# A change to a kernel

A Trainium2 kernel in raw Bass. Each change is traced through the code before it is run; then its result is given, and at the end why.

## The inputs

From the reference program:

~~~python
D_MODEL = 1024
BATCH = 1
SEQ = 1024
DEPTH = 1
HEAD_DIM = 64
NSA_HEADS = D_MODEL // (2 * HEAD_DIM)
FOX_HEADS = D_MODEL // (2 * HEAD_DIM)
NSA_KV_HEADS = max(1, NSA_HEADS // 4)
NSA_HPG = NSA_HEADS // NSA_KV_HEADS
NSA_WIDTH = NSA_HEADS * HEAD_DIM
FOX_WIDTH = FOX_HEADS * HEAD_DIM
MIX_WIDTH = NSA_WIDTH + FOX_WIDTH
KV_WIDTH = NSA_KV_HEADS * HEAD_DIM
CMP_BLOCK = 32
CMP_STRIDE = 16
CMP_HIDDEN = 2 * HEAD_DIM
SEL_BLOCK = 64
N_SELECT = 16
WINDOW = 512
NSA_Q_BLOCK = 64
FOX_Q_BLOCK = 128
ROPE_THETA = 500000.0
ROPE_DIM = HEAD_DIM // 4
N_GROUPS = 4
EXPERTS_PER_GROUP = 4
N_EXPERTS = N_GROUPS * EXPERTS_PER_GROUP
TOP_K_IN_GROUP = 2
D_EXPERT = D_MODEL // 2
PLE_DIM = 256
EPS = 1e-6
NEG_INF = -1e30
FORCE_BONUS = 1e4
IN_SPLITS = (NSA_WIDTH, KV_WIDTH, KV_WIDTH, KV_WIDTH, KV_WIDTH, KV_WIDTH, KV_WIDTH,
             3 * NSA_HEADS, FOX_WIDTH, FOX_WIDTH, FOX_WIDTH, FOX_HEADS)
IN_COLS = sum(IN_SPLITS)
kernel_name = 'hymba_nsa_fox_hmoe_layer'
~~~

The reference program's inputs, by name, type and shape:

~~~text
x: float32 [1, 1024, 1024]
p: float32 [1, 1, 1024, 256]
positions: int32 [1, 1024]
g_mix: float32 [1, 1024]
w_in: float32 [1, 1024, 2848]
b_nsa_gate: float32 [1, 24]
b_forget: float32 [1, 8]
pe_cmp_k: float32 [1, 32, 64]
w_cmp_k1: float32 [1, 2048, 128]
w_cmp_k2: float32 [1, 128, 64]
pe_cmp_v: float32 [1, 32, 64]
w_cmp_v1: float32 [1, 2048, 128]
w_cmp_v2: float32 [1, 128, 64]
beta_nsa: float32 [1, 512]
beta_fox: float32 [1, 512]
w_out: float32 [1, 1024, 1024]
g_ffn: float32 [1, 1024]
w_group: float32 [1, 1024, 4]
b_group: float32 [1, 4]
w_router: float32 [1, 1024, 16]
b_router: float32 [1, 16]
w_gate_e: float32 [1, 16, 1024, 512]
w_up_e: float32 [1, 16, 1024, 512]
w_down_e: float32 [1, 16, 512, 1024]
g_ple: float32 [1, 1024]
w_ple_gate: float32 [1, 1024, 1024]
b_ple_gate: float32 [1, 1024]
w_ple_proj: float32 [1, 256, 1024]
g_final: float32 [1024]
~~~

## The kernel

This version passes the check below. Parts that the changes do not touch are left out, as marked.

~~~python
from contextlib import ExitStack
import numpy as np
import concourse.bass as bass
from concourse import mybir
F32 = mybir.dt.float32
F32R = mybir.dt.float32r
BF16 = mybir.dt.bfloat16
I32 = mybir.dt.int32
U32 = mybir.dt.uint32
ALU = mybir.AluOpType
ACT = mybir.ActivationFunctionType
X = mybir.AxisListType.X
P = 128
D = 1024
S = 1024
KD = D // P
NT = S // P
HD = 64
NH = 8
GROUPS = 2
SCALE = HD ** -0.5
CMP_BLOCK, CMP_STRIDE = 32, 16
N_CMP = (S - CMP_BLOCK) // CMP_STRIDE + 1
# ... lines 24 to 33 left out
TILES = (2 * S) // P + NE - 1
FEWEST = (2 * S) // P
SLOTS = (TILES + 1) * P
ROPE_HALF = HD // 8
# ... lines 38 to 46 left out
def constants():
# ... lines 48 to 51 left out
    for h in (0, HD):
# ... lines 53 to 66 left out
    rope = (a % HD) < 2 * ROPE_HALF
# ... lines 68 to 76 left out
class Tally:
    def __init__(self, sem, base=0):
        self.sem, self.base, self.n = sem, base, 0
    def inc(self, ins):
        ins.then_inc(self.sem, 1)
        self.n += 1
    def wait(self, eng):
        eng.wait_ge(self.sem, self.base + self.n)
# ... lines 85 to 88 left out
def wait_alone(eng, sem, value, passed):
    eng.wait_ge(sem, value)
    eng.sem_inc(passed, 1)
# ... lines 92 to 103 left out
    def sb(self, name, shape, dt=F32):
        return self.ctx.enter_context(self.nc.sbuf_tensor(f"{self.name}_{name}", shape, dt))
    def ps(self, name, shape, dt=F32):
        return self.ctx.enter_context(self.nc.psum_tensor(f"{self.name}_{name}", shape, dt))
    def sem(self, name):
        self.sems.append(self.nc.alloc_semaphore(f"{self.name}_{name}"))
        return self.sems[-1]
    def block(self):
        return self.nc.Block()
def stage_project(nc, a, K, T):
# ... lines 114 to 116 left out
    with Scope(nc, "prj") as sc:
# ... lines 118 to 120 left out
        hT_hi = sc.sb("hT_hi", [P, KD, S], F32R)
        hT_lo = sc.sb("hT_lo", [P, KD, S], F32R)
# ... lines 123 to 125 left out
        feat = sc.sb("feat", [P, 2, S])
        turn = sc.sb("turn", [P, S // 2])
# ... lines 128 to 136 left out
        ang, whole, over, ang_c = (K["vb"][:, 2 * n:2 * n + 2, :].rearrange("p a n -> p (a n)") for n in range(4))
        pos, turns = (K["vsw"][:].rearrange("p a n -> p (a n)")[:, n * S:(n + 1) * S].bitcast(I32) for n in range(2))
# ... lines 139 to 166 left out
        with sc.block() as block:
            @block.sync
            def _(sp):
# ... lines 170 to 172 left out
                for t in range(1, NT):
# ... lines 174 to 179 left out
                    if t == 3:
                        sp.dma_start(pos, a["positions"].to_broadcast((P, S))).then_inc(pos_in, 16)
# ... lines 182 to 186 left out
                with sp.Fori(0, NFIX // 2) as i:
                    for s in range(2):
                        sp.wait_ge(split_hi, i * 2 + (NFIX + s - 1))
                        sp.wait_ge(split_lo, i * 2 + (NFIX + s - 1))
                        sp.dma_start(w_raw[:, s, :, :],
                                     w_d[:, :, bass.ds(i * (2 * P) + (C_QB + s * P), P)]).then_inc(w_in_[s], 16)
# ... lines 193 to 201 left out
            def _(pool):
# ... lines 203 to 210 left out
                with pool.Fori(0, NFIX // 2) as i:
                    for s in range(2):
                        pool.wait_ge(evac, i * 4 + (2 * NFIX + 2 * s + 2))
                        pool.dma_start(T["feat"][bass.ds(i * 2 + (NFIX + s), 1)].rearrange("a p n -> p (a n)"),
# ... lines 215 to 218 left out
            def _(act):
# ... lines 220 to 228 left out
                for t in range(NT):
                    if t + 1 < NT:
                        norm(t + 1)
                    for h in range(2):
                        act.wait_ge(turned, 2 * t + h + 1)
                        nc.scalar.activation(hT_hi[:, 4 * h:4 * h + 4, t * P:(t + 1) * P],
                                             ps_x[:, h, :].rearrange("p (k n) -> p k n", k=4),
                                             ACT.Copy).then_inc(up_hi, 1)
                def split(n, s):
                    act.wait_ge(w_in_[s], n[0])
                    act.wait_ge(product, n[1])
                    nc.scalar.activation(w_hi[:, s], w_raw[:, s], ACT.Copy).then_inc(split_hi, 1)
                def copy_out(s, h, product_at, stored_at, kept=None, scale=1.0):
# ... lines 242 to 245 left out
                    nc.scalar.activation(out[:, h * 512:(h + 1) * 512], ps_w[:, h, :], ACT.Copy,
                                         scale=scale).then_inc(evac, 1)
                for s in range(2):
                    act.wait_ge(w_in_[s], 16)
                    nc.scalar.activation(w_hi[:, s], w_raw[:, s], ACT.Copy).then_inc(split_hi, 1)
# ... lines 251 to 271 left out
                for n in range(3):
# ... lines 273 to 276 left out
                    nc.scalar.activation(v_hi[:, :, 0:w], v_raw[:, :, 0:w], ACT.Copy).then_inc(vs_hi, 1)
            @block.vector
            def _(dve):
                own = Tally(own_dve)
                dve.wait_ge(gain_in, 16)
                def norm(t):
# ... lines 283 to 286 left out
                    own.inc(nc.vector.reciprocal(rstd[:, t:t + 1], rstd[:, NT + t:NT + t + 1]))
# ... lines 288 to 310 left out
                def step(ins):
                    steps.inc(ins)
# ... lines 313 to 332 left out
                steps.inc(nc.vector.tensor_copy(K["maskb"][:], c[:, K_DIAG:K_DIAG + (2 + NT) * P]))
                steps.inc(nc.vector.tensor_copy(K["identb"][:], c[:, K_ID:K_ID + P]))
# ... lines 335 to 340 left out
                for n, (_, _, rope) in enumerate(FIXED):
                    if rope:
                        for h in range(2):
# ... lines 344 to 348 left out
                            own.inc(nc.vector.tensor_tensor(f, f, cos_t[:, h * 512:(h + 1) * 512], ALU.mult))
# ... lines 350 to 364 left out
                for n in range(3):
                    w = sum(x[1] for x in VCH[n])
                    for t in range(NT):
                        dve.wait_ge(v_product, n * NT + t + 1)
                        out = K["vb"][:, t, n * 256:(n + 1) * 256] if n < 2 else K["vsw"][:, t, 0:w]
# ... lines 370 to 427 left out
def stage_compress(nc, a, K, T):
    with Scope(nc, "cmp") as sc:
        PAIRS = CMP_BLOCK // 2
        N_WIN = S // CMP_STRIDE + 1
        tok = sc.sb("tok", [P, 2, GROUPS, S + CMP_BLOCK])
        w1 = sc.sb("w1", [P, 2, PAIRS, P])
        w2 = sc.sb("w2", [P, 2, HD])
        pe_rows = sc.sb("pe_rows", [PAIRS, 2, 2 * HD])
# ... lines 436 to 440 left out
        fT = sc.sb("fT", [NH, S])
        fe = sc.sb("fe", [NH, S])
        ones = sc.sb("ones", [NH, S])
        cum = sc.sb("cum", [NH, S])
        bf = sc.sb("bf", [NH, 1])
        cum_hi = sc.sb("cum_hi", [NH, S], F32R)
        cum_lo = sc.sb("cum_lo", [NH, S], F32R)
# ... lines 448 to 466 left out
        with sc.block() as block:
            @block.sync
            def _(sp):
                for kv, pe_ in enumerate(("pe_cmp_k", "pe_cmp_v")):
                    sp.dma_start(pe_rows[:, kv, :], a[pe_][0].rearrange("(m h) d -> m (h d)", h=2)).then_inc(pe_in, 16)
                for g in range(GROUPS):
                    for h in range(2):
                        sp.dma_start(tok[h * HD:(h + 1) * HD, :, g, 0:S - h],
                                     K["tokT"][g * HD:(g + 1) * HD, :, h:S]).then_inc(tok_in, 16)
# ... lines 476 to 478 left out
                for g in range(GROUPS):
                    for half in range(2):
                        sp.dma_start(kc_dup[half * HD:(half + 1) * HD, g, :],
                                     kc[g * HD:(g + 1) * HD, :]).then_inc(dup_in, 16)
# ... lines 483 to 487 left out
            def _(pe):
# ... lines 489 to 507 left out
                for g in range(GROUPS):
                    last = nc.tensor.matmul(ps_k[g * HD:(g + 1) * HD, 0:N_CMP], w2[:, 0, :], hid[:, g, 0:N_CMP],
                                            start=True, stop=True)
                last.then_inc(k_made, 1)
                for g in range(GROUPS):
                    last = nc.tensor.matmul(ps_b[0:N_CMP, 256 + g * HD:256 + (g + 1) * HD], hid[:, 2 + g, 0:N_CMP],
# ... lines 514 to 532 left out
                    nc.scalar.activation(hid[:, 2 * kv:2 * kv + 2, 0:N_CMP], hid_of(kv)[:, :, 0:N_CMP], ACT.Sigmoid,
                                         bias=bias[:, kv:kv + 1]).then_inc(hid_sig, 1)
            @block.vector
            def _(dve):
                own = Tally(own_dve)
                def step(ins):
                    own.inc(ins)
                    own.wait(dve)
                own.inc(nc.vector.memset(ones[:], 1.0))
                own.inc(nc.vector.memset(K["vc"][:], 0.0))
                own.inc(nc.vector.memset(K["kc_raw"][:], 0.0))
                own.inc(nc.vector.memset(kc[:], 0.0))
                dve.wait_ge(pe_turned, 1)
                for g in range(GROUPS):
                    nc.vector.tensor_copy(tok[:, :, g, S:S + CMP_BLOCK - 1:2],
                                          ps_b[:, 0:2 * PAIRS].rearrange("p (a j) -> p a j", a=2)).then_inc(pe_copied, 1)
                dve.wait_ge(small_in, 48)
                dve.wait_ge(f_turned, 1)
                step(nc.vector.tensor_scalar(fT[:], ps_f[0:NH, :], bf[:, 0:1], None, ALU.add))
                step(nc.vector.tensor_scalar(fe[:], fT[:], -1.0, None, ALU.mult))
                step(nc.vector.tensor_tensor(fe[:], fe[:], fT[:], ALU.min))
                nc.vector.tensor_scalar(fT[:], fT[:], 0.0, None, ALU.min).then_inc(fe_made, 1)
                dve.wait_ge(gate_in, 16)
                nc.vector.tensor_tensor(K["gate"][:], K["vsw"][:, :, 256:280],
                                        bg[:].unsqueeze(1).to_broadcast((P, NT, 3 * NH)),
                                        ALU.add).then_inc(gate_in, 1)
                dve.wait_ge(g_exp, 1)
                step(nc.vector.tensor_scalar(K["gate"][:], K["gate"][:], 1.0, None, ALU.add))
                step(nc.vector.reciprocal(K["gate"][:], K["gate"][:]))
                dve.wait_ge(f_ln, 1)
                dve.wait_ge(fe_made, 1)
                step(nc.vector.tensor_tensor(fT[:], fT[:], fe[:], ALU.subtract))
                step(nc.vector.tensor_tensor_scan(cum[:], ones[:], fT[:], 0.0, ALU.mult, ALU.add))
                step(nc.vector.tensor_copy(cum_hi[:], cum[:]))
                nc.vector.tensor_tensor(cum_lo[:], cum[:], cum_hi[:].bitcast(F32), ALU.subtract).then_inc(cum_made, 1)
                dve.wait_ge(hid_made, 2)
                nc.vector.tensor_copy(bias[:], ps_h[:, :, N_WIN - 1]).then_inc(bias_copied, 1)
                dve.wait_ge(bias_copied, 1)
                for kv in range(2):
                    dve.wait_ge(hid_sig, kv + 1)
                    h = hid[:, 2 * kv:2 * kv + 2, 0:N_CMP]
                    nc.vector.scalar_tensor_tensor(h, hid_of(kv)[:, :, 0:N_CMP], bias[:, kv:kv + 1], h, ALU.add,
                                                   ALU.mult).then_inc(hid_act, 1)
                dve.wait_ge(k_made, 1)
                nc.vector.tensor_copy(kc[:, 0:N_CMP], ps_k[:, 0:N_CMP]).then_inc(k_copied, 1)
                dve.wait_ge(k_copied, 1)
                dve.wait_ge(v_made, 1)
                step(nc.vector.tensor_copy(K["vc"][0:N_CMP, :, :],
                                           ps_b[0:N_CMP, 256:384].rearrange("p (g d) -> p g d", g=GROUPS)))
                dve.wait_ge(k_rotated, 1)
                ends = slice(CMP_BLOCK - 1, CMP_BLOCK + CMP_STRIDE * (N_CMP - 1), CMP_STRIDE)
                step(nc.vector.tensor_tensor(kc_turn[:, 0:N_CMP], ps_k[:, 256:256 + N_CMP], K["sin"][:, ends], ALU.mult))
                step(nc.vector.tensor_tensor(kc[:, 0:N_CMP], kc[:, 0:N_CMP], K["cos"][:, ends], ALU.mult))
                nc.vector.tensor_tensor(kc[:, 0:N_CMP], kc[:, 0:N_CMP], kc_turn[:, 0:N_CMP], ALU.add
                                        ).then_inc(k_roped, 1)
                dve.wait_ge(dup_in, 64)
                step(nc.vector.tensor_copy(K["kc_raw"][:, :, 0:64], kc_dup[:]))
                step(nc.vector.tensor_copy(K["kc_hi"][:], K["kc_raw"][:]))
                step(nc.vector.tensor_tensor(K["kc_lo"][:], K["kc_raw"][:], K["kc_hi"][:].bitcast(F32), ALU.subtract))
class Soft:
    def __init__(self, at, blocks, gate):
        self.at, self.blocks, self.gate = at, blocks, gate
def attention_steps(sparse):
    steps = []
    for qt in range(NT):
        full = [("k", kt, "diag" if kt == qt else None) for kt in range(qt + 1)]
        steps.append((qt, full, [Soft(0, [("v", kt) for kt in range(qt + 1)], 1)]))
        if sparse:
            lo = max(0, qt - WB)
            near = [("w", kt, "diag" if kt == qt else "far" if kt == qt - WB else None) for kt in range(lo, qt + 1)]
            steps.append((qt, near + [("c", 0, ("cmp", qt))],
                          [Soft(0, [("vw", kt) for kt in range(lo, qt + 1)], 2), Soft(len(near), [("vc", 0)], 0)]))
    return steps
def stage_attention(nc, K, T, sparse):
    name = "nsa" if sparse else "fox"
# ... lines 608 to 614 stand in the diff
        k_lo = [sc.sb(f"k_lo{s}", [P, S], F32R) for s in range(NK)]
        if sparse:
            w_hi = [sc.sb(f"w_hi{s}", [P, S], F32R) for s in range(NK)]
            w_lo = [sc.sb(f"w_lo{s}", [P, S], F32R) for s in range(NK)]
            gate_h = [sc.sb(f"gate_h{s}", [P, NT, 3]) for s in range(2)]
        else:
            v_h = [sc.sb(f"v_h{s}", [P, NT, HD]) for s in range(2)]
            cum_k = [sc.sb(f"cum_k{s}", [P, S], F32R) for s in range(2)]
            sel2 = sc.sb("sel2", [P, P], F32R)
        prob = sc.sb("prob", [P, 2, S])
        probT = sc.sb("probT", [P, 4, 4, P])
        o_h = [sc.sb(f"o_h{s}", [P, NT, HD]) for s in range(2)]
        mx = sc.sb("mx", [P, 2, 2])
        sums = sc.sb("sums", [P, 4, 2])
        wt = sc.sb("wt", [P, 4, 2])
        ps_s = sc.ps("ps_s", [P, 2, 1024])
        ps_t = sc.ps("ps_t", [P, 2, 512])
# ... lines 632 to 639 stand in the diff
        passed, q_rounded, head_part = sc.sem("passed"), sc.sem("q_rounded"), sc.sem("head_part")
        q_bytes = 32 if sparse else 64
        pv_group, own_pool, own_dve, k_rounded = (
            sc.sem(n) for n in ("pv_group", "own_pool", "own_dve", "k_rounded"))
        k_ready = [sc.sem(f"k_ready{g}") for g in range(GROUPS)]
        k_rounded1 = sc.sem("k_rounded1")
        def at(softs, i):
            return slice(len(softs) - 1 - i, len(softs) - i)
        one = attention_steps(sparse)
        steps = [(s, *x) for s in range(2) for x in one]
        N = len(steps)
        groups = []
        for n, (s, qt, cols, softs) in enumerate(steps):
            for b in range(0, len(cols), 4):
                groups.append((n, b, min(4, len(cols) - b)))
        NGR = len(groups)
        assert NGR % 2 == 0
        first_group = [min(i for i, g in enumerate(groups) if g[0] == n) for n in range(N)] + [NGR]
        TURNS = NH // 2
        runs = [(0, 0, 2), (1, 2, 4)] if sparse else [(None, 0, TURNS)]
        head0 = 0 if sparse else NH
        def feat_rows(row, half):
            return T["feat"][row, half * HD:(half + 1) * HD, :]
        with sc.block() as block:
            @block.sync
            def _(sp):
                def load_raw(s, it):
                    for row0, dst in ((0 if sparse else 8, q_raw[s]),) + (() if sparse else ((12, k_raw[s]),)):
                        row = T["feat"][bass.ds(it + row0, 1)].rearrange("a p n -> p (a n)")
                        for half in range(2):
                            sp.dma_start(dst[half * HD:(half + 1) * HD, :],
                                         row[s * HD:(s + 1) * HD, :]).then_inc(q_in[s], 16)
                def load_cum(s, it):
                    sp.dma_start(cum_k[s][0:2, :].bitcast(F32),
                                 T["cum"][bass.ds(it * 2 + s, 1)].rearrange("a b n -> (a b) n")).then_inc(k_in[s], 16)
                def load_keys(w, g):
                    if w:
                        sp.wait_ge(k_ready[g], 1)
                    for half in range(2):
                        sp.dma_start(k_raw[g][half * HD:(half + 1) * HD, :], feat_rows(6 + w, g)).then_inc(k_in[g], 16)
                if sparse:
                    load_keys(0, 0)
                for s in range(2):
                    load_raw(s, 0)
                if sparse:
                    for w, g in ((1, 0), (0, 1), (1, 1)):
                        load_keys(w, g)
                if not sparse:
                    sp.wait_ge(own_dve, 3)
                    for s in range(2):
                        load_cum(s, 0)
                with sp.Fori(1, TURNS) as it:
                    for s in range(2):
                        sp.wait_ge(head_ready[s], it)
                        load_raw(s, it)
                    if not sparse:
                        for s in range(2):
                            sp.wait_ge(head_done[s], it)
                            load_cum(s, it)
            @block.gpsimd
# ... lines 700 to 712 stand in the diff
                        own.inc(nc.gpsimd.tensor_copy(k_hi[s][:], k_raw[s][:]))
# ... lines 714 to 724 stand in the diff
                                          o_h[s][:]).then_inc(o_kept[s], 1)
                if sparse:
                    for w, (hi, lo) in enumerate(((k_hi, k_lo), (w_hi, w_lo))):
                        pool.wait_ge(k_in[1], 32 * (w + 1))
                        nc.gpsimd.tensor_copy(hi[1][:], k_raw[1][:]).then_inc(k_rounded1, 1)
                        pool.wait_ge(k_rounded1, w + 1)
                        nc.gpsimd.tensor_tensor(lo[1][:], k_raw[1][:], hi[1][:].bitcast(F32),
# ... lines 732 to 740 stand in the diff
            def turns(eng, body):
                for g, a0, a1 in runs:
                    with eng.Fori(a0, a1) as it:
                        body(g, it)
            @block.tensor
            def _(pe):
                ident = K["c"][:, K_ID:K_ID + P]
                if not sparse:
                    pe.wait_ge(own_dve, 3)
                def scores(g, it, n):
                    s, qt, cols, softs = steps[n]
                    if n % len(one) == 0:
                        pe.wait_ge(head_ready[s], it + 1)
                        if sparse:
                            pe.wait_ge(k_ready[g], 1)
                        else:
                            pe.wait_ge(k_in[s], it * 16 + 16)
                    if sparse and n == 1:
                        pe.wait_ge(k_ready[g], 2)
                    pe.wait_ge(expd, it * N + (n - 1 if n >= 2 else 0) + 1)
                    q = q_st[s][:, qt * P:(qt + 1) * P]
                    pieces, b = [], 0
                    while b < len(cols):
                        e = b + 1
                        while e < len(cols) and e % 4 and cols[e][0] == cols[b][0]:
                            e += 1
                        pieces.append((b, e))
                        b = e
                    started = set()
                    for i, (b, e) in enumerate(pieces):
                        src, kt, _ = cols[b]
                        out = ps_s[:, n % 2, b * P:e * P]
                        ks = slice(kt * P, (kt + e - b) * P)
                        kk = g if sparse else s
                        if src == "k":
                            parts = (k_hi[kk][:, ks], k_lo[kk][:, ks])
                        elif src == "w":
                            parts = (w_hi[kk][:, ks], w_lo[kk][:, ks])
                        else:
                            parts = (K["kc_hi"][:, kk, :], K["kc_lo"][:, kk, :])
                        bank = b // 4
                        masks = [(j, cols[j][2]) for j in range(b, e) if cols[j][2]]
                        lastpiece = i + 1 == len(pieces) or pieces[i + 1][0] // 4 != bank
                        last = nc.tensor.matmul(out, q, parts[0], start=bank not in started, stop=False,
                                                skip_group_check=True)
                        started.add(bank)
                        last = nc.tensor.matmul(out, q, parts[1], start=False,
                                                stop=lastpiece and not masks and sparse, skip_group_check=True)
                        if not sparse:
                            last = nc.tensor.matmul(out, sel2[:], cum_k[s][:, ks], start=False,
                                                    stop=lastpiece and not masks, skip_group_check=True)
                        for m, (j, kind) in enumerate(masks):
                            col = 0 if kind == "diag" else P if kind == "far" else (2 + kind[1]) * P
                            last = nc.tensor.matmul(ps_s[:, n % 2, j * P:(j + 1) * P], K["identb"][:],
                                                    K["maskb"][:, col:col + P], start=False,
                                                    stop=lastpiece and m == len(masks) - 1, skip_group_check=True)
                    last.then_inc(scored, 1)
                def turn_group(g, it, gr):
                    n, b, w = groups[gr]
                    pe.wait_ge(evac[gr % 2], it * (NGR // 2) + (gr // 2) + 1)
                    for j in range(w):
                        last = nc.tensor.transpose(ps_t[:, gr % 2, j * P:(j + 1) * P],
                                                   prob[:, n % 2, (b + j) * P:(b + j + 1) * P], ident)
                    last.then_inc(turned, 1)
                def values(g, it, gr):
# ... lines 806 to 811 stand in the diff
                        blk = b + j
                        i = max(k for k, so in enumerate(softs) if so.at <= blk)
                        src, kt = softs[i].blocks[blk - softs[i].at]
                        if src == "v":
                            val = K["vsw"][:, kt, g * HD:(g + 1) * HD] if sparse else v_h[s][:, kt, :]
                        elif src == "vw":
                            val = K["vsw"][:, kt, 128 + g * HD:128 + (g + 1) * HD]
                        else:
                            val = K["vc"][:, g, :]
                        last = nc.tensor.matmul(ps_o[:, n % 2, i * HD:(i + 1) * HD], probT[:, gr % 4, j, :], val,
                                                start=(blk == 0), stop=(blk == softs[i].at + len(softs[i].blocks) - 1),
                                                skip_group_check=True)
                    last.then_inc(pv_group, 1)
                def body(g, it):
                    scores(g, it, 0)
                    scores(g, it, 1)
                    for n in range(N + 1):
                        if n < N:
                            pe.wait_ge(expd, it * N + (n + 2))
                            for gr in range(first_group[n], first_group[n + 1]):
                                turn_group(g, it, gr)
                        if n + 2 < N:
                            scores(g, it, n + 2)
                        if n:
                            for gr in range(first_group[n - 1], first_group[n]):
                                values(g, it, gr)
                        if n and n % len(one) == 0:
                            pe.wait_ge(pv_group, it * NGR + first_group[n])
                            pe.sem_inc(head_done[steps[n - 1][0]], 1)
                turns(pe, body)
            def copy_group(eng, it, gr, copy):
                n, b, w = groups[gr]
                eng.wait_ge(turned, it * NGR + (gr + 1))
                if gr >= 4:
                    eng.wait_ge(pv_group, it * NGR + (gr - 3))
                copy(probT[:, gr % 4, 0:w, :], ps_t[:, gr % 2, 0:w * P].rearrange("p (j n) -> p j n", n=P)
                     ).then_inc(evac[gr % 2], 1)
            @block.scalar
            def _(act):
                act.sem_inc(expd, 1)
                act.sem_inc(evac[1], 1)
                def keys(w):
                    act.wait_ge(k_in[0], 32 * (w + 1))
                    nc.scalar.activation((w_hi if w else k_hi)[0][:], k_raw[0][:], ACT.Copy).then_inc(k_rounded, 1)
                def first_head(s):
# ... lines 857 to 866 stand in the diff
                    keys(1)
                    first_head(1)
                else:
                    first_head(0)
                    first_head(1)
                def exps(it, n):
                    s, qt, cols, softs = steps[n]
                    act.wait_ge(maxed, it * N + (n + 1))
                    if n >= 2:
                        act.wait_ge(turned, it * NGR + first_group[n - 1])
                    for i, so in enumerate(softs):
                        r = slice(so.at * P, (so.at + len(so.blocks)) * P)
                        last = nc.scalar.activation(prob[:, n % 2, r], ps_s[:, n % 2, r], ACT.Exp,
                                                    bias=mx[:, n % 2, i:i + 1], scale=-1.0,
                                                    accum_out=sums[:, n % 4, at(softs, i)])
                    last.then_inc(expd, 1)
                def body(g, it):
                    exps(it, 0)
                    exps(it, 1)
                    for n in range(N):
                        for gr in range(first_group[n], first_group[n + 1]):
                            if gr % 2 == 1:
                                copy_group(act, it, gr, lambda o, x: nc.scalar.activation(o, x, ACT.Copy))
                        if n + 2 < N:
                            exps(it, n + 2)
                turns(act, body)
            @block.vector
            def _(dve):
                dve.sem_inc(evac[0], 1)
                dve.sem_inc(weighed, 1)
                def keys(w):
                    hi, lo = (w_hi, w_lo) if w else (k_hi, k_lo)
                    dve.wait_ge(k_rounded, w + 1)
                    nc.vector.tensor_tensor(lo[0][:], k_raw[0][:], hi[0][:].bitcast(F32),
                                            ALU.subtract).then_inc(k_ready[0], 1)
                def first_head(s):
                    dve.wait_ge(q_in[s], q_bytes)
# ... lines 904 to 916 stand in the diff
                    first_head(0)
                    keys(1)
                    first_head(1)
                else:
                    nc.vector.tensor_copy(sel2[:], K["c"][:, K_ONE:K_ONE + P]).then_inc(own_dve, 1)
                    for s in range(2):
                        nc.vector.tensor_scalar(cum_k[s][:], K["cos"][:], 0.0, None, ALU.mult).then_inc(own_dve, 1)
                    first_head(0)
                    first_head(1)
                OWN0 = 0 if sparse else 3
                def max_of(it, n):
                    s, qt, cols, softs = steps[n]
                    dve.wait_ge(scored, it * N + (n + 1))
                    if n >= 2:
                        dve.wait_ge(expd, it * N + n)
                    else:
                        dve.wait_ge(expd, it * N + 1)
                    for i, so in enumerate(softs):
                        r = slice(so.at * P, (so.at + len(so.blocks)) * P)
                        last = nc.vector.tensor_reduce(mx[:, n % 2, i:i + 1], ps_s[:, n % 2, r], X, ALU.min)
                    last.then_inc(maxed, 1)
                def weigh(it, n, own):
                    s, qt, cols, softs = steps[n]
                    k = len(softs)
                    dve.wait_ge(pv_group, it * NGR + first_group[n + 1])
                    w = wt[:, n % 4, 0:k]
                    own.inc(nc.vector.reciprocal(w, sums[:, n % 4, 0:k]))
                    own.wait(dve)
                    o = o_h[s][:, qt, :]
                    if n % len(one) == 0:
                        dve.wait_ge(o_kept[s], it + 1)
                    if not sparse:
                        nc.vector.tensor_scalar(o, ps_o[:, n % 2, 0:HD], w, None,
                                                ALU.mult).then_inc(weighed, 1)
                    elif k == 1:
                        nc.vector.tensor_scalar(o, ps_o[:, n % 2, 0:HD], w, gate_h[s][:, qt, 1:2],
                                                ALU.mult, ALU.mult).then_inc(weighed, 1)
                    else:
                        own.inc(nc.vector.tensor_tensor(w, w, gate_h[s][:, qt, 0:3:2], ALU.mult))
                        own.wait(dve)
                        if qt == 0:
                            own.inc(nc.vector.tensor_tensor(wt[:, n % 4, 0:1], wt[:, n % 4, 0:1],
                                                            K["c"][:, K_VALID:K_VALID + 1], ALU.mult))
                            own.wait(dve)
                        dve.wait_ge(weighed, it * N + (n + 1))
                        own.inc(nc.vector.scalar_tensor_tensor(o, ps_o[:, n % 2, 0:HD], wt[:, n % 4, 1:2], o,
                                                               ALU.mult, ALU.add))
                        own.wait(dve)
                        nc.vector.scalar_tensor_tensor(o, ps_o[:, n % 2, HD:2 * HD], wt[:, n % 4, 0:1], o,
                                                       ALU.mult, ALU.add).then_inc(weighed, 1)
                    if n % len(one) == len(one) - 1:
                        dve.wait_ge(weighed, it * N + (n + 2))
                        dve.sem_inc(o_made[s], 1)
                def plan(own, it):
                    max_of(it, 0)
                    max_of(it, 1)
                    for n in range(N):
                        for gr in range(first_group[n], first_group[n + 1]):
                            if gr % 2 == 0:
                                copy_group(dve, it, gr, nc.vector.tensor_copy)
                        if n >= 2:
                            weigh(it, n - 2, own)
                        if n + 2 < N:
                            max_of(it, n + 2)
                    weigh(it, N - 2, own)
                    weigh(it, N - 1, own)
                OWN = 2 * N + 2 if sparse else N
                def body(g, it):
                    own = Tally(own_dve, it * OWN + OWN0)
                    plan(own, it)
                    assert own.n == OWN, (own.n, OWN)
                turns(dve, body)
def stage_mix(nc, a, K, T):
    with Scope(nc, "mix") as sc:
        HALF = NH * HD
# ... lines 992 to 1023 left out
        with sc.block() as block:
# ... lines 1025 to 1067 left out
            def _(act):
                def split():
                    for k in range(KD):
                        act.wait_ge(w_in[k % 2], 16 * (k // 2 + 1))
                        nc.scalar.activation(w_hi[:, k, :], w_raw[:, k % 2, :], ACT.Copy).then_inc(split_hi, 1)
# ... lines 1073 to 1079 left out
                def turn(t):
                    for h in range(2):
# ... lines 1082 to 1084 left out
                        nc.scalar.activation(mT_hi[:, t % 2, 4 * h:4 * h + 4, :],
                                             ps_x[:, h, :].rearrange("p (k n) -> p k n", k=4),
                                             ACT.Copy).then_inc(m_hi, 1)
# ... lines 1088 to 1095 left out
                def route(t):
                    for h in range(2):
# ... lines 1098 to 1100 left out
                        nc.scalar.activation(uT[:, 4 * h:4 * h + 4, :],
                                             ps_u[:, h, :].rearrange("p (k n) -> p k n", k=4),
                                             ACT.Copy).then_inc(u_copied, 1)
                tiles(norm, turn, leave, mix, route, split)
            @block.vector
            def _(dve):
# ... lines 1107 to 1113 left out
                def norm(t):
# ... lines 1115 to 1118 left out
                    own.inc(nc.vector.reciprocal(rs[:, t, 0:2], rt[:, t, 0:2]))
# ... lines 1120 to 1140 left out
                def mix(t):
# ... lines 1142 to 1145 left out
                    own.inc(nc.vector.reciprocal(rs[:, t, 2:3], rt[:, t, 2:3]))
# ... lines 1147 to 1156 left out
                own.inc(nc.vector.tensor_copy(K["lg"][:], ps_l[:, 0:NT * (NG + NE)].rearrange("p (t n) -> p t n", t=NT)))
# ... lines 1158 to 1211 left out
def stage_route(nc, K, T):
    with Scope(nc, "rte") as sc:
        def sb(name, *shape):
            return sc.sb(name, [P, *shape])
# ... lines 1216 to 1244 left out
        with sc.block() as block:
            @block.vector
            def _(dve):
                own = Tally(own_dve)
                def step(ins):
                    own.inc(ins)
# ... lines 1251 to 1350 left out
def stage_moe(nc, a, K, T):
# ... lines 1352 to 1354 left out
    with Scope(nc, "moe") as sc:
# ... lines 1356 to 1382 left out
        passed, ended, zero_made, zero_out = (sc.sem(n) for n in ("passed", "ended", "zero_made", "zero_out"))
# ... lines 1384 to 1392 left out
        def is_new(eng, i):
            return eng.value_load(K["tnew"][0:1, bass.ds(i, 1)], min_val=0, max_val=1)
        def place(eng, i):
            return eng.value_load(K["tord"][0:1, bass.ds(i, 1)], min_val=0, max_val=NE - 1)
        def last_used(eng):
            return eng.value_load(K["last"][0:1, 0:1], min_val=FEWEST - 1, max_val=TILES - 1)
        with sc.block() as block:
            @block.sync
            def _(sp):
                def load_g(e, before=None):
                    for ch in range(GC):
# ... lines 1404 to 1406 left out
                        for m, w in enumerate((wg_d, wu_d)):
                            src = w[bass.ds(e, 1), ch * P:(ch + 1) * P, :].rearrange("a p n -> p (a n)")
                            sp.dma_start(g_raw[:, ch, m, :], src).then_inc(g_in[ch], 16)
                def load_d(e, before=None):
                    for ch in range(DC):
# ... lines 1412 to 1414 left out
                        src = wd_d[bass.ds(e, 1), ch * P:(ch + 1) * P, :].rearrange("a p n -> p (a n)")
# ... lines 1416 to 1420 left out
                def load(i):
                    with sp.If(is_new(sp, i) != 0):
                        e = sp.value_load(K["texp"][0:1, bass.ds(i, 1)], min_val=0, max_val=NE - 1)
# ... lines 1424 to 1428 left out
                with sp.Fori(1, FEWEST) as i:
# ... lines 1430 to 1432 left out
                    with sp.Else():
                        sp.dma_start(T["y"][bass.ds(i * P + (FEWEST - 1) * P, P), :].rearrange("p (a n) -> p a n", n=ZW),
# ... lines 1435 to 1443 left out
            def _(pool):
                def gather(i):
                    nc.gpsimd.tensor_copy(idx[:], K["stok"][:, bass.ds(i, 1)]).then_inc(idx_set, 1)
                    wait_alone(pool, idx_set, i + 1, passed)
                    pool.indirect_dma_start(xg[:], None, T["u"],
                                            bass.IndirectOffsetOnAxis(ap=idx[:, 0:1], axis=0)).then_inc(x_in, 16)
                end = last_used(pool)
                def gather_next(i):
                    wait_alone(pool, x_turned, i * 2, passed)
# ... lines 1453 to 1455 left out
                wait_alone(pool, x_in, end * 16 + 32, passed)
            @block.scalar
            def _(act):
                def split_g(i, o, ch, room=True):
# ... lines 1460 to 1462 left out
                    nc.scalar.activation(g_hi[:, ch % GR], g_raw[:, ch], ACT.Copy).then_inc(s_ghi, 1)
                def split_d(i, o, ch, room=True):
# ... lines 1465 to 1467 left out
                    nc.scalar.activation(d_hi[:, ch % DR], d_raw[:, ch], ACT.Copy).then_inc(s_dhi, 1)
# ... lines 1469 to 1478 left out
                def x_part(i):
                    for h in range(2):
                        act.wait_ge(x_turned, i * 2 + (h + 1))
                        nc.scalar.activation(xT_hi[:, 4 * h:4 * h + 4, :],
                                             ps_x[:, h, :].rearrange("p (k n) -> p k n", k=4),
                                             ACT.Copy).then_inc(x_hi, 1)
# ... lines 1485 to 1487 left out
                def h_part(i):
                    act.wait_ge(h_turned, i + 1)
                    nc.scalar.activation(hT_hi[:], ps_h[:].rearrange("p (k n) -> p k n", k=KF),
                                         ACT.Copy).then_inc(h_hi, 1)
                def y_copy(i, first=False):
# ... lines 1493 to 1495 left out
                    nc.scalar.activation(y[:], ps_y[:].rearrange("p a n -> p (a n)"), ACT.Copy).then_inc(y_made, 1)
                    act.wait_ge(y_made, i + 1)
                    act.dma_start(T["y"][bass.ds(i * P, P), :], y[:]).then_inc(y_out, 16)
# ... lines 1499 to 1636 left out
def stage_finish(nc, a, K, T, out):
    with Scope(nc, "fin") as sc:
# ... lines 1639 to 1663 left out
        (mixed, vec_in, split_hi, split_lo, summed, sq, var, root, v_made, turned, v_hi, v_lo, gated, projected,
         sig, added, f_var, f_root, o_made, o_out, own_dve) = (
            sc.sem(n) for n in ("mixed", "vec_in", "split_hi", "split_lo", "summed", "sq", "var", "root",
                                "v_made", "turned", "v_hi", "v_lo", "gated", "projected", "sig", "added", "f_var",
                                "f_root", "o_made", "o_out", "own_dve"))
# ... lines 1669 to 1673 left out
        with sc.block() as block:
            @block.sync
            def _(sp):
# ... lines 1677 to 1689 left out
                for t in range(NT):
                    sp.wait_ge(o_made, t + 1)
# ... lines 1692 to 1696 left out
            def _(pool):
                for t in range(NT):
                    if t >= 2:
                        pool.wait_ge(summed, 2 * t - 2)
                    for k in range(2):
                        pool.indirect_dma_start(ys[:, t % 2, k, :], None, T["y"],
                                                bass.IndirectOffsetOnAxis(ap=K["slot"][:, k, t:t + 1], axis=0)
# ... lines 1704 to 1719 left out
            def _(act):
                def split():
                    for k in range(KD + KP):
                        act.wait_ge(w_in[k % WR], 16 * (k // WR + 1))
                        nc.scalar.activation(w_hi[:, k, :], w_raw[:, k % WR, :], ACT.Copy).then_inc(split_hi, 1)
# ... lines 1725 to 1730 left out
                def turn(t):
                    for h in range(3):
# ... lines 1733 to 1736 left out
                        nc.scalar.activation(vT_hi[:, t % 2, 4 * h:4 * h + n, :],
                                             ps_x[:, h, 0:n * P].rearrange("p (k n) -> p k n", k=n),
                                             ACT.Copy).then_inc(v_hi, 1)
# ... lines 1740 to 1752 left out
            def _(dve):
# ... lines 1754 to 1760 left out
                def head(t):
# ... lines 1762 to 1772 left out
                    own.inc(nc.vector.reciprocal(rs[:, t, 0:1], rt[:, t, 0:1]))
# ... lines 1774 to 1791 left out
                def tail(t):
# ... lines 1793 to 1799 left out
                    own.inc(nc.vector.reciprocal(rs[:, t, 1:2], rt[:, t, 1:2]))
# ... lines 1801 to 1803 left out
                    nc.vector.scalar_tensor_tensor(ot[:], h, rs[:, t, 1:2], gfin[:], ALU.mult,
                                                   ALU.mult).then_inc(o_made, 1)
# ... lines 1806 to 1840 left out
def build(nc, a, out):
    T = {
        "feat": nc.dram_tensor("feat", [16, P, S], F32).ap(),
        "cum": nc.dram_tensor("cum", [NH, 2, S], F32).ap(),
        "h": nc.dram_tensor("h_rows", [NT, P, D], F32).ap(),
        "u": nc.dram_tensor("u_rows", [S, D], F32).ap(),
        "y": nc.dram_tensor("y_rows", [TILES * P, D], F32).ap(),
    }
    K = {}
    with Scope(nc, "all") as outer:
# ... lines 1851 to 1858 left out
        with Scope(nc, "att") as inner:
            for name, shape, dt in (("o", [P, NT, D], F32),):
                K[name] = inner.sb(name, shape, dt)
            with Scope(nc, "tok") as tok:
                for name, shape, dt in (
                        ("maskb", [P, (2 + NT) * P], BF16), ("identb", [P, P], BF16), ("cos", [P, S], F32),
                        ("sin", [P, S], F32), ("vb", [P, NT, NH * HD], F32), ("vsw", [P, NT, 288], F32),
                        ("gate", [P, NT, 3 * NH], F32), ("vc", [P, GROUPS, HD], F32),
# ... lines 1867 to 1872 left out
                stage_attention(nc, K, T, sparse=True)
                stage_attention(nc, K, T, sparse=False)
# ... lines 1875 to 1882 left out
def kernel(**inputs):
# ... lines 1884 to 1894 left out
    out = nc.dram_tensor("out", (1, S, D), F32, kind="ExternalOutput").ap()
# ... lines 1896 to 1898 left out
~~~

## The check

Each version is built for the chip and then run in the instruction-level simulator with its race detector on. The run must end, and the outputs must be finite and agree with the reference within bounds. A version can fail by a data race, a semaphore race, a deadlock, NaN or inf, wrong values, a read of memory that it has not written, or a refusal by the build. The simulator fills memory that was never written with NaN and refuses most reads of bytes that still belong to an earlier tile.

## Change 1, to the kernel above

~~~diff
--- before.py
+++ after.py
@@ -608,7 +608,6 @@
     with Scope(nc, name) as sc:
         q_raw = [sc.sb(f"q_raw{s}", [P, S]) for s in range(2)]
         q_st = [sc.sb(f"q_st{s}", [P, S], F32R) for s in range(2)]
-        q_tmp = sc.sb("q_tmp", [P, S], F32R)
         NK = GROUPS if sparse else 2
         k_raw = [sc.sb(f"k_raw{s}", [P, S]) for s in range(NK)]
         k_hi = [sc.sb(f"k_hi{s}", [P, S], F32R) for s in range(NK)]
@@ -632,8 +631,8 @@
         ps_o = sc.ps("ps_o", [P, 2, 512])
         q_in = [sc.sem(f"q_in{s}") for s in range(2)]
         k_in = [sc.sem(f"k_in{s}") for s in range(2)]
-        head_ready, head_done, o_kept, o_made = (
-            [sc.sem(f"{n}{s}") for s in range(2)] for n in ("head_ready", "head_done", "o_kept", "o_made"))
+        head_ready, head_done, v_ready, o_kept, o_made = (
+            [sc.sem(f"{n}{s}") for s in range(2)] for n in ("head_ready", "head_done", "v_ready", "o_kept", "o_made"))
         scored, maxed, expd, turned, weighed = (
             sc.sem(n) for n in ("scored", "maxed", "expd", "turned", "weighed"))
         evac = [sc.sem(f"evac{b}") for b in range(2)]
@@ -700,13 +699,11 @@
             def _(pool):
                 for s in range(2):
                     pool.sem_inc(o_kept[s], 1)
-                PER = 3 if sparse else 5
+                PER = 2 if sparse else 3
                 def prepare(s, it, before):
                     own = Tally(own_pool, before * (2 * PER) + s * PER)
                     wait_alone(pool, q_in[s], it * q_bytes + q_bytes, passed)
-                    own.inc(nc.gpsimd.tensor_copy(q_tmp[:], q_raw[s][:]))
-                    wait_alone(pool, own.sem, own.base + own.n, passed)
-                    own.inc(nc.gpsimd.tensor_copy(q_st[s][0:HD, :], q_tmp[0:HD, :].bitcast(F32)))
+                    own.inc(nc.gpsimd.tensor_copy(q_st[s][:], q_raw[s][:]))
                     if sparse:
                         own.inc(nc.gpsimd.tensor_copy(gate_h[s][:], K["gate"][:, :, bass.ds(it * 6 + s * 3, 3)]))
                     else:
@@ -714,11 +711,12 @@
                         wait_alone(pool, own.sem, own.base + own.n, passed)
                         own.inc(nc.gpsimd.tensor_tensor(k_lo[s][:], k_raw[s][:], k_hi[s][:].bitcast(F32),
                                                         ALU.subtract))
-                        own.inc(nc.gpsimd.tensor_copy(v_h[s][:], K["vb"][:, :, bass.ds(it * (2 * HD) + s * HD, HD)]))
                     wait_alone(pool, own.sem, own.base + own.n, passed)
-                    nc.gpsimd.tensor_tensor(q_st[s][HD:P, :], q_raw[s][HD:P, :], q_tmp[HD:P, :].bitcast(F32),
+                    nc.gpsimd.tensor_tensor(q_st[s][HD:P, :], q_raw[s][HD:P, :], q_st[s][HD:P, :].bitcast(F32),
                                             ALU.subtract).then_inc(head_ready[s], 1)
-                    wait_alone(pool, head_ready[s], it + 1, passed)
+                    if not sparse:
+                        nc.gpsimd.tensor_copy(v_h[s][:], K["vb"][:, :, bass.ds(it * (2 * HD) + s * HD, HD)]
+                                              ).then_inc(v_ready[s], 1)
                 def keep(s, it):
                     wait_alone(pool, o_made[s], it + 1, passed)
                     nc.gpsimd.tensor_copy(K["o"][:, :, bass.ds(it * (2 * HD) + (head0 * HD + s * HD), HD)],
@@ -732,9 +730,9 @@
                                                 ALU.subtract).then_inc(k_ready[1], 1)
                 with pool.Fori(0, TURNS - 1) as it:
                     for s in range(2):
-                        keep(s, it)
                         wait_alone(pool, head_done[s], it + 1, passed)
                         prepare(s, it + 1, it)
+                        keep(s, it)
                 for s in range(2):
                     keep(s, TURNS - 1)
                     pool.wait_ge(o_kept[s], TURNS + 1)
@@ -806,6 +804,8 @@
                     n, b, w = groups[gr]
                     s, qt, cols, softs = steps[n]
                     pe.wait_ge(evac[gr % 2], it * (NGR // 2) + (gr // 2) + 2)
+                    if not sparse and gr == first_group[n] and n % len(one) == 0:
+                        pe.wait_ge(v_ready[s], it + 1)
                     if gr == first_group[n]:
                         pe.wait_ge(weighed, it * N + (n - 1 if n >= 2 else 0) + 1)
                     for j in range(w):
@@ -857,10 +857,7 @@
                     act.wait_ge(q_in[s], q_bytes)
                     if not sparse:
                         nc.scalar.activation(k_hi[s][:], k_raw[s][:], ACT.Copy).then_inc(k_rounded, 1)
-                    if s:
-                        act.wait_ge(head_ready[0], 1)
-                    nc.scalar.activation(q_tmp[HD:P, :], q_raw[s][HD:P, :], ACT.Copy).then_inc(q_rounded, 1)
-                    nc.scalar.activation(q_st[s][0:HD, :], q_raw[s][0:HD, :], ACT.Copy).then_inc(q_rounded, 1)
+                    nc.scalar.activation(q_st[s][:], q_raw[s][:], ACT.Copy).then_inc(q_rounded, 1)
                 if sparse:
                     keys(0)
                     first_head(0)
@@ -904,13 +901,13 @@
                     if sparse:
                         nc.vector.tensor_copy(gate_h[s][:], K["gate"][:, :, 3 * s:3 * s + 3]).then_inc(head_part, 1)
                     else:
-                        nc.vector.tensor_copy(v_h[s][:], K["vb"][:, :, s * HD:(s + 1) * HD]).then_inc(head_part, 1)
+                        nc.vector.tensor_copy(v_h[s][:], K["vb"][:, :, s * HD:(s + 1) * HD]).then_inc(v_ready[s], 1)
                         dve.wait_ge(k_rounded, s + 1)
                         nc.vector.tensor_tensor(k_lo[s][:], k_raw[s][:], k_hi[s][:].bitcast(F32),
                                                 ALU.subtract).then_inc(head_part, 1)
-                    dve.wait_ge(q_rounded, 2 * s + 2)
-                    dve.wait_ge(head_part, (s + 1) * (1 if sparse else 2))
-                    nc.vector.tensor_tensor(q_st[s][HD:P, :], q_raw[s][HD:P, :], q_tmp[HD:P, :].bitcast(F32),
+                    dve.wait_ge(q_rounded, s + 1)
+                    dve.wait_ge(head_part, s + 1)
+                    nc.vector.tensor_tensor(q_st[s][HD:P, :], q_raw[s][HD:P, :], q_st[s][HD:P, :].bitcast(F32),
                                             ALU.subtract).then_inc(head_ready[s], 1)
                 if sparse:
                     keys(0)
~~~

### Trace

1. Hunks in order.
 - `q_tmp` goes: one `[P, S]` F32R SBUF tile fewer.
 - `v_ready` is added: two semaphores in each attention stage.
 - Pool `prepare`: `PER` becomes 2 (sparse) or 3 (fox). One copy fills all of `q_st[s]`, and the subtract is in place on `q_st[s][HD:P]`. `v_h` moves after the subtract and raises `v_ready[s]`. The trailing wait on `head_ready[s]` is removed.
 - Pool loop: `keep(s, it)` moves from before the `head_done` wait to after `prepare(s, it + 1, it)`.
 - PE `values`: a fox-only wait on `v_ready[s]`.
 - ACT `first_head`: one full `q_st[s]` copy, `q_rounded` raised once per head, and the wait on `head_ready[0]` removed.
 - DVE `first_head`: `v_h` raises `v_ready[s]`, the waits become `s + 1`, and the subtract is in place.

2. `q_tmp` and the split. Does any printed reader of `q_tmp` remain? Its copies, both subtracts and the ACT write are all replaced. `q_st[s][:]` is first written as F32R from `q_raw[s][:]`, so both halves hold the rounded part. The subtract then leaves `q_raw - rounded` in partitions 64 to 127. That is the same pair of values as before. Both SBUF inputs start at partition 64, the same quadrant, so the two-quadrant hazard that the Trainium skill gives for VectorE does not arise. In and out coincide exactly, at one element to one element. Space only shrinks.

3. Pool counts. Sparse, `it=0, s=0`: base 0, `q_st` and `gate_h` make 2, and the wait is for 2. `s=1` has base `0 + 2`. The next trip has `before=1`, base 4, equal to the increments made. Fox: `q_st` 1, `k_hi` 2, wait 2, `k_lo` 3, wait 3, and base for `s=1` is 3. The Trainium skill's page on GPSIMD says that consecutive Pool instructions are no barrier between cores, so the wait before the subtract matters. `wait_alone(pool, own.sem, own.base + own.n, passed)` still stands directly before it and covers the `q_st` copy.

4. ACT and DVE first heads. `q_rounded` reaches 1 after head 0's copy and 2 after head 1's, and DVE waits for `s + 1`. ACT is strict FIFO, so the increments come in that order. `head_part` gets one per head in sparse (`gate_h`) and one in fox (`k_lo`), and the wait is `s + 1`. The ACT wait on `head_ready[0]` protected only the shared `q_tmp`; each `q_st[s]` is its own tile, written after `act.wait_ge(q_in[s], q_bytes)`.

5. `v_ready`, fox. DVE brings it to 1 for turn 0, and each Pool `prepare(s, it + 1, it)` adds one. PE waits for `it + 1` at the first group of steps 0 and `len(one)`, before any matmul that reads `v_h[s]`. Pool overwrites `v_h[s]` only after `head_done[s]` reaches `it + 1`. PE raises that behind `pe.wait_ge(pv_group, it * NGR + first_group[n])`, so the old values have been read and the old `v_ready` wait has passed. In sparse no one waits on it.

6. The removed wait on `head_ready[s]` at the end of `prepare`. Could the next `prepare` of that head collide with the unfinished subtract? It first waits for `head_done[s]`, which PE raises only after waiting for that `head_ready[s]`. SP's reload of `q_raw[s]` waits for `head_ready[s]` as well. `keep` and the `v_h` copy touch other tiles. This removal loses nothing needed.

7. The moved `keep`, as to progress. Turn 1's first weigh of head 0 needs `o_kept[0] >= 2`, from `keep(0, 0)`. That follows `prepare(0, 1, 0)`, which needs `head_done[0] >= 1`, already reachable in turn 0. `keep(0, 0)` needs `o_made[0] >= 1`, raised after weigh 15 of turn 0; that weigh does not need the later keep. `prepare(1, 1, 0)` follows once head 1 is done. No cycle appears.

8. The moved `keep`, as to data. It held a wait, `wait_alone(pool, o_made[s], it + 1, passed)`, which used to stand before `prepare`. What did that order besides `o_h`? DVE raises `o_made[s]` only after `dve.wait_ge(weighed, it * N + (n + 2))` at the head's last step, so all weighs of the head had finished. Those weighs read `gate_h[s][:, qt, 1:2]` (k = 1) and `gate_h[s][:, qt, 0:3:2]` (k = 2). In sparse, `prepare` writes `gate_h[s][:]` for the next turn.

9. Does `head_done[s]` order the same thing? Sparse has `len(one) = 16` and `N = 32`. For head 0, PE raises it in its `n = 16` trip after `pv_group >= first_group[16]`. DVE's `weigh(0, 15)` itself starts only at `dve.wait_ge(pv_group, it * NGR + first_group[16])`, the same count. So `head_done[0]` comes no later than the start of weigh 15's work, not after it.

10. Does PE wait on DVE far enough by some other line? `values` for step 15 waits for `weighed >= 14 + 1 = 15`. With the initial 1 that means 14 weighs, steps 0 to 13. Weighs 14 and 15 are uncovered. The `evac[0]` waits cover copies up to step 15. In `plan`, DVE issues the copies of 15 before `weigh(13)`, so they do not cover weigh 14 or 15. `expd` for step 17 needs only `max_of(17)`, issued after `weigh(13)`.

11. Does another wait in `prepare` cover it? `q_in[0] >= 64` comes from SP, which waited for `head_ready[0] >= 1`, old news by then. The own waits count Pool copies. Hence at `it=0, s=0` Pool runs `own.inc(nc.gpsimd.tensor_copy(gate_h[s][:], K["gate"][:, :, bass.ds(it * 6 + s * 3, 3)]))` with no order against DVE's reads of `gate_h[0]` in weighs 14 and 15. The bytes overlap: the whole `[P, NT, 3]` tile against row `qt = 7`. Head 1 has the same gap at weighs 30 and 31. If Pool is early, head 0's last query tile also takes head 2's gates.

12. Fox after that: it has no `gate_h`, and its weighs read `sums`, `wt` and `ps_o` and write `o_h`, none written by `prepare`. Its reordering appears closed by steps 5 and 6.

13. Weighing: the only fault found is the missing order between Pool's `gate_h[s]` write and DVE's last two weighs of that head. It exists on every schedule, from the first sparse turn. Wrong gates may follow, but the unordered pair should be reported first. The forecast is a data race.

Verdict before the run: it fails with a data race (chance of passing: 4 in 100).

### Result

The version failed with a data race.

~~~text
RaceCondition: Single-core race (core 0)
WRITE(nsa_gate_h0) without proper synchronization with prior op READ(nsa_gate_h0) which is DVE instruction #261, but this WRITE is only synchronized with DVE instructions through #257.
Prior Instruction I-5035 : DVE TensorScalarPtr wait:S[nsa_own_dve]>=R[DVE_tmp_5032] out=[dt.float32@nsa_o_h0_set+448:[[512, 128], [1, 64]]] in=[dt.float32@nsa_ps_o_set:[[1024, 128], [1, 64]], dt.float32@nsa_wt_set+4:[[8, 128], [1, 1]], dt.float32@nsa_gate_h0_set+22:[[24, 128], [1, 1]]] op0=AluOpType.mult reverse0=False op1=AluOpType.mult reverse1=False apply_transpose=False is_tensor_scalar_addr=False is_scalar_tensor_tensor=False is_tensor_tensor_scan=False negate_second_output=False  update:S[nsa_weighed]++1
Current Instruction I-2282 :  PL TensorCopy out=[dt.float32@nsa_gate_h0_set:[[24, 128], [1, 24]]] in=[dt.float32@tok_gate_set:R[Pool_tmp_2287][[192, 128], [24, 8], [1, 3]]]  update:S[nsa_own_pool]++1
~~~

## Trying a fix

Steps 8 to 11 found this fault. The WRITE is `prepare`'s `nsa_gate_h0` copy. DVE #261 reads offset 22, which is `7 * 3 + 1`, in weigh 14; the write is ordered only through #257. The copy needs the `o_made[s]` wait that the moved `keep` took along.

~~~diff
--- before.py
+++ after.py
@@ -706,4 +706,5 @@
                     own.inc(nc.gpsimd.tensor_copy(q_st[s][:], q_raw[s][:]))
                     if sparse:
+                        wait_alone(pool, o_made[s], before + 1, passed)
                         own.inc(nc.gpsimd.tensor_copy(gate_h[s][:], K["gate"][:, :, bass.ds(it * 6 + s * 3, 3)]))
                     else:
~~~

`o_made[s]` reaches `before + 1` only after all weighs of that head in the old turn, so both late gate reads are ordered. `own` still counts two. A cycle is the new risk, but weighs 15 and 31 need nothing from this `prepare` or the later `keep`; the next `o_made` increment follows that `keep`. Fox has no `gate_h` and keeps its order. What remains is a fault in fox or in the in-place subtract that this race hid. Chance of passing: 88 in 100.

The patched version failed with a data race.

~~~text
RaceCondition: Serialization hazard (Pool instruction with Q7 core 0 reading SBUF partitions 64-79 then Pool instruction with Q7 core 4 reading SBUF partitions 64-79): the earlier instruction is Pool instruction #26 and engine Pool is only synchronized with Pool instructions through #25 when the current instruction issues; two Q7 cores both reading, or both writing, the same 16 SBUF partitions at the same time can corrupt data and hang the Pool engine (seen on trn2 hardware). Make the Pool engine wait for the earlier instruction's completion before it issues the current one.
Earlier instruction:
I-2297 :  PL TensorTensor out=[dt.float32r@nsa_q_st0_set+65536:[[1024, 64], [1, 1024]]] in=[dt.float32@nsa_q_raw0_set+65536:[[1024, 64], [1, 1024]], dt.float32@nsa_q_st0_set+65536:[[1024, 64], [1, 1024]]] op=AluOpType.subtract  update:S[nsa_head_ready0]++1
Current instruction:
[cut]
~~~

### A second try, on top of the first

The run no longer reports the `gate_h` race, which the first patch cured; a second fault that it hid now shows. The earlier instruction, Pool #26, is `prepare`'s subtract on `q_st[0][HD:P]`. Its operands start at partition 64, so core 0 reads partitions 64 to 79. The current instruction is cut. In the code the next Pool compute instruction is `keep(0, 0)`'s copy of `o_h[0]`, whose operand starts at partition 0, so its core 4 reads those partitions. Only #25, `gate_h`, is awaited; `o_made[0]` says nothing of the subtract. The change set this off by deleting the wait on `head_ready[s]`, so step 6 was wrong. In fox the `v_h` copy follows the subtract in the same way. One restored wait directly after the subtract serves both.

~~~diff
--- before.py
+++ after.py
@@ -716,4 +716,5 @@
                     nc.gpsimd.tensor_tensor(q_st[s][HD:P, :], q_raw[s][HD:P, :], q_st[s][HD:P, :].bitcast(F32),
                                             ALU.subtract).then_inc(head_ready[s], 1)
+                    wait_alone(pool, head_ready[s], it + 1, passed)
                     if not sparse:
                         nc.gpsimd.tensor_copy(v_h[s][:], K["vb"][:, :, bass.ds(it * (2 * HD) + s * HD, HD)]
~~~

DVE's first increment and one per `prepare` bring `head_ready[s]` to exactly `it + 1`, so the wait ends when the subtract does and cannot block. The next Pool instruction, `keep` or fox's `v_h` copy, then finds the cores done. Entering the subtract, the `own` wait covers every earlier Pool instruction, `keep` included. All other printed Pool operands in these stages start at partition 0. A hidden fox ordering fault is the remaining risk, and looks small. Chance of passing: 90 in 100.

The patched version passed the check.

The pass bears out both waits together; the patched version was not run on a chip. It cures both faults. It gives up the removal of the `head_ready[s]` wait and part of the overlap: sparse `prepare` stops at `o_made[s]` before `gate_h`. The `gate_h` copy could instead follow the subtract, with its own semaphore. "Only #25, `gate_h`, is awaited" is loosely put: order reaches through #25, which is that copy. Fox's gap was not run alone.

## Why change 1 failed

An overwrite must be ordered after every read of the old bytes; that follows from the code and the first message. Before the change, the `o_made[s]` wait in `keep(s, it)` stood ahead of `prepare` and supplied this. The gap could matter on a chip too: the Trainium skill's overview says that engines run in parallel, synchronize only through semaphores, and that unsynced access to the same memory is a real hazard. No run shows wrong gates.

The second run showed another rule. The Q7 cores of a Pool compute instruction are counted from the start partition of its operand, so an operand that starts at 64 and one that starts at 0 and reaches past partition 63 put two different cores on the same 16 partitions. Such a pair, where both read or both write those partitions, needs a completion wait or an explicit drain between its instructions, even where they share no tile, and the hazard is real on trn2. Before the change, the wait on `head_ready[s]` at the end of `prepare` supplied it.

The trace in hindsight. The forecast was right. Steps 8 and 11 decided it and hold.

Step 10 places `max_of(17)` rightly after `weigh(13)`, but PE does not wait for the exp of step 17 before it raises `head_done[0]`. In PE's n = 16 trip the wait is `expd` >= 18, which with the initial 1 is 17 exps, steps 0 to 16; `max_of(16)` is issued after `weigh(12)`. The cover is weaker still, so the conclusion holds. Step 9's ground is too weak for "`head_done[0]` comes no later than the start of weigh 15's work": PE and DVE wait for the same `pv_group` count, and nothing orders weigh 15 before PE's increment. The missing order is all that the argument needs.

Step 6 is false at "This removal loses nothing needed": it looked at shared tiles and not at which core serves which partitions, and the second message refutes it. Step 13's "the only fault found" therefore missed one, and step 12's "appears closed by steps 5 and 6" fails with step 6: by the code, fox's `v_h` copy had the same gap. The first message shows the missing order for head 0; the gap at head 1 follows from the code, not run. In the patched version the moved `keep` stands in both stages.

To carry over. When a call that contains a wait is moved past a buffer refill, list every tile that the wait protected, not just the one the call touches; here `o_made` also guarded `gate_h` through DVE's last two weighs of a head, which a PE completion count did not cover. Before a wait between two Pool instructions is removed, compare the start partitions of their operands as well as their tiles.
